# A change to a kernel

A Trainium2 kernel in raw Bass. Each change is traced through the code before it is run; then its result is given, and at the end why.

## The inputs

From the reference program:

~~~python
D_MODEL = 1024
BATCH = 1
SEQ = 128
DEPTH = 2
DEC_BATCH = 1
DEC_SEQ = 512
PAST_LEN = 128
GRID_W = 64
ML_HEADS = 4
ML_HEAD_DIM = 128
ML_WIDTH = ML_HEADS * ML_HEAD_DIM
ML_CHUNK = 64
CV_WIDTH = 512
CV_TAPS = 3
NA_HEADS = 8
NA_HEAD_DIM = 64
NA_WIDTH = NA_HEADS * NA_HEAD_DIM
NA_WIN_ROWS = 8
NA_WIN_COLS = 16
NA_QBLOCK = 16
NA_KBAND = 32
N_BRANCH = 3
N_EXPERTS = 16
EC_CAPACITY_FACTOR = 2
MOE_FF = 1024
ROPE_BASE = 10000.0
NORM_EPS = 1e-6
PROJ_SIZES = (ML_WIDTH, ML_WIDTH, ML_WIDTH, ML_WIDTH, 2 * ML_HEADS, 2 * ML_HEADS,
              CV_WIDTH, CV_WIDTH, CV_WIDTH, NA_WIDTH, NA_WIDTH, NA_WIDTH, N_BRANCH * D_MODEL)
PROJ_WIDTH = sum(PROJ_SIZES)
kernel_name = 'hybrid_mlstm_conv_natten_ec_diffusion_step'
~~~

The reference program's inputs, by name, type and shape:

~~~text
x_prompt: float32 [1, 128, 1024]
x_sample: float32 [1, 512, 1024]
c: float32 [1, 1024]
cache_ctx_k: float32 [1, 2, 128, 8, 64]
cache_ctx_v: float32 [1, 2, 128, 8, 64]
state_mlstm_c: float32 [1, 2, 2, 4, 128, 128]
state_mlstm_n: float32 [1, 2, 2, 4, 128]
state_mlstm_m: float32 [1, 2, 2, 4]
c_ctx: float32 [1024]
ada_w: float32 [2, 1024, 6144]
ada_b: float32 [2, 6144]
norm1_g: float32 [2, 1024]
norm2_g: float32 [2, 1024]
w_in: float32 [2, 1024, 8208]
b_in: float32 [2, 8208]
ml_fbias: float32 [2, 2, 4]
ml_out_g: float32 [2, 512]
cv_w: float32 [2, 3, 512]
na_q_g: float32 [2, 64]
na_k_g: float32 [2, 64]
na_rpb: float32 [2, 8, 15, 31]
w_pa: float32 [2, 512, 1024]
w_pb: float32 [2, 512, 1024]
w_pc: float32 [2, 512, 1024]
w_o: float32 [2, 1024, 1024]
w_router: float32 [2, 1024, 16]
w_gate: float32 [2, 16, 1024, 1024]
w_up: float32 [2, 16, 1024, 1024]
w_down: float32 [2, 16, 1024, 1024]
~~~

## The kernel

This version passes the check below. Parts that the changes do not touch are left out, as marked.

~~~python
import concourse.bass as bass
from concourse import mybir
from contextlib import ExitStack
import numpy as np
F32 = mybir.dt.float32
F32R = mybir.dt.float32r
ALU = mybir.AluOpType
ACT = mybir.ActivationFunctionType
AX = mybir.AxisListType
P = 128
D = 1024
KD = D // P
DEPTH = 2
TP, TS = 128, 512
T = TP + TS
HALF = T // 2
# ... lines 17 to 21 left out
WB = 512
KB = WB // P
# ... lines 24 to 41 left out
Q_BV = 98
NPRM = Q_BV + 2 * WB
B_MQ, B_MK, B_MO, B_CB, B_CC, B_CH, B_NQ, B_NK, B_GT = 0, 4, 12, 16, 20, 24, 28, 32, 40
K_ID, K_ONE, K_BLK, K_ROT, K_COS, K_SIN = 0, 128, 256, 384, 512, 1024
K_TRI, K_IOTA, K_SEL = 1536, 1792, 1856
NCONST = 1858
NSLOT = 4
CHUNK = 2048
# ... lines 50 to 56 left out
R_CONV = R_NV + 2
R_MERGE = R_CONV + 6
R_O = R_MERGE + 18
R_EXP = R_O + 4
EXP_CHUNKS = 12
FFN_CHUNKS = NE * EXP_CHUNKS
NW = 3
# ... lines 64 to 66 left out
assert MIX_SPLITS % 2 == 0
RING_LAYER = R_EXP + FFN_CHUNKS
assert ADA_FIRST == 2 * NSLOT and FFN_CHUNKS % NW == 0
# ... lines 70 to 72 left out
def ring_slot(l, q):
    return (l * RING_LAYER + q) % NSLOT
def ring_uses(l, q):
    return (l * RING_LAYER + q) // NSLOT
# ... lines 77 to 79 left out
assert ada_of(3 * KD - 1)[-1] == len(ADA_ALL) - 1
class Signal:
    def __init__(self, sem, per_layer, unit=1):
        self.sem, self.per_layer, self.unit = sem, per_layer, unit
    def at(self, l, k):
        return self.sem, (l * self.per_layer + k) * self.unit
def step_program(nc, xT, cond, const, prm, rowp, biasT, ckT, cv, c0, ada_w, w_in, w_pa, w_pb, w_pc,
                 w_o, w_router, w_gate, w_up, w_down, yT, new_k, new_v, new_cn, new_m, nv_dram, x_dram):
    with ExitStack() as ctx:
        def sb(name, shape, dtype=F32):
            return ctx.enter_context(nc.sbuf_tensor(name, shape, dtype))
        def signal(name, per_layer, unit=1):
            return Signal(ctx.enter_context(nc.semaphore(name)), per_layer, unit)
        def semaphore(name):
            return ctx.enter_context(nc.semaphore(name))
        ring = sb("ring", [P, NSLOT, CHUNK])
        w_hi = sb("w_hi", [P, 2, CHUNK], F32R)
        w_lo = sb("w_lo", [P, 2, CHUNK], F32R)
        with nc.sbuf_tensor("x", [P, KD, T], F32) as x:
            pass
        h_hi = sb("h_hi", [P, KD, T], F32R)
        with nc.sbuf_tensor("h", [P, KD, T], F32) as h:
            pass
        with nc.sbuf_tensor("w_third", [P, 2, CHUNK], F32R) as w_third:
            with nc.sbuf_tensor("act_row", [P, 2, 512], F32) as act_row:
                pass
        h_lo = sb("h_lo", [P, KD, T], F32R)
        cst = sb("cst", [P, NCONST])
        par = sb("par", [P, NPRM])
        rowpar = sb("rowpar", [8, 4])
        cond_in = sb("cond_in", [P, KD, 2])
        silu_c = sb("silu_c", [P, KD, 32])
        apar = sb("apar", [P, DEPTH, NADA])
# ... lines 113 to 127 left out
        ARENA, FF_REST = 21760, 1408
        arena_space = ExitStack()
        arena = arena_space.enter_context(nc.sbuf_tensor("arena", [P, ARENA], F32))
        arena_space.close()
        M_HI = 11520
        with ExitStack() as overlay:
# ... lines 134 to 139 stand in the diff
        xg_lo = sb("xg_lo", [P, KD, 4, CAP], F32R)
        act_hi = sb("act_hi", [P, KD, CAP], F32R)
# ... lines 142 to 144 left out
        scat_s = sb("scat_s", [P, TS], F32R)
# ... lines 146 to 148 left out
        FF_AT = ARENA - FF_REST
        ps = ctx.enter_context(nc.psum_tensor("ps", [P, 8, 512], F32))
        def view(at, *shape, store=arena, size=ARENA):
            n = int(np.prod(shape))
            assert at + n <= size
            a = store[:, at:at + n]
            if len(shape) == 1:
                return a
            names = "abcd"[:len(shape)]
            return a.rearrange("p (%s) -> p %s" % (" ".join(names), " ".join(names)),
                               **{c: s for c, s in zip(names, shape)})
        ident = cst[:, K_ID:K_ID + P]
        ones = cst[:, K_ONE:K_ONE + P]
        blkones = cst[:, K_BLK:K_BLK + P]
        rotate = cst[:, K_ROT:K_ROT + P]
        cosT = cst[:, K_COS:K_COS + TS]
        sinT = cst[:, K_SIN:K_SIN + TS]
# ... lines 166 to 175 left out
        Y_TOP = ARENA - KB * T
        y_ml = view(Y_TOP, KB, T)
        y_na = view(Y_TOP - KB * T, KB, T)
        y_cv = view(Y_TOP - 2 * KB * T, KB, T)
# ... lines 180 to 194 left out
        ktok = rstd[:, 0:WB].rearrange("p (a b) -> p a b", a=HM)
        qi = view(W_AT + 4096, 2, TS)
# ... lines 197 to 201 left out
        assert H_AT + HM * NTILE + 8 <= Y_TOP
        h_ml = view(Y_TOP, HM, NTILE, P)
# ... lines 204 to 210 left out
        vband = view(11264, 2, 2, WB)
        probT = view(13312, 2, NKEY)
        att_tok = rstd[:, 0:WB]
        NA_C = 14080
        cks = view(NA_C, KB, P)
        cvs = view(NA_C + 512, WB)
        nvp = view(NA_C + 1024, WB)
        nvst = view(NA_C + 1536, 2, WB)
        assert NA_C + 2560 <= Y_TOP - KB * T
        cc_t = view(0, KB, T)
# ... lines 221 to 226 stand in the diff
        def ff(at, *shape):
            return view(at, *shape, store=arena_rest, size=FF_REST)
# ... lines 229 to 241 left out
        xg_f = par[:, Q_BV:Q_BV + 2 * 4 * CAP].rearrange("p (a e c) -> p a e c", a=2, e=4)
        wra = par[:, Q_BV + 2 * 4 * CAP:Q_BV + 2 * 4 * CAP + 2 * KD * NE].rearrange("p (g k e) -> p g k e", g=2, k=KD)
        w_his = [w_hi[:, 0, :], w_hi[:, 1, :], w_third[:, 0, :]]
        w_los = [w_lo[:, 0, :], w_lo[:, 1, :], w_third[:, 1, :]]
        slot_landed = [semaphore(f"slot{s}_landed") for s in range(NSLOT)]
        slot_used = [semaphore(f"slot{s}_used") for s in range(NSLOT)]
# ... lines 248 to 266 left out
        h_split = signal("h_split", KD)
# ... lines 268 to 270 left out
        unit_full = signal("unit_full", 1)
# ... lines 272 to 309 left out
        yml_ready = signal("yml_ready", KB)
# ... lines 311 to 324 left out
        att_scaled = signal("att_scaled", 5)
        out_turned = signal("out_turned", 5)
# ... lines 327 to 333 stand in the diff
        tok_ps = signal("tok_ps", 10)
        tok_copied = signal("tok_copied", 10)
# ... lines 336 to 365 left out
        ff_hi_ready = signal("ff_hi_ready", FFN_CHUNKS)
# ... lines 367 to 375 left out
        pool_passed = semaphore("pool_passed")
# ... lines 377 to 393 left out
        U_GATE, U_ADA, U_Y = [], {}, []
# ... lines 395 to 409 left out
        unit_full.per_layer = full_before[-1]
        act_emptied.per_layer = act_before[-1]
        dve_emptied.per_layer = dve_before[-1]
        def bank(u):
            return 2 * ((u - U_WO) % 3) if U_WO <= u < U_WO + KD else 2 * (u % 4)
        def filled(l, u):
            return unit_full.at(l, full_before[u] + 1)
# ... lines 417 to 440 left out
        def ff_slot(l, g):
            return ring_slot(l, R_EXP + g)
        def ff_landed(l, g):
            return slot_landed[ff_slot(l, g)], (ring_uses(l, R_EXP + g) + 3) * 16
        def ff_lo_ready(l, g):
            return slot_used[ff_slot(l, g)], ring_uses(l, R_EXP + g) + 1
        def ff_hi_free(l, g):
            if g < 2:
                return hi_used[g], (l + 1) * (MIX_SPLITS // 2) + 1
            return ff_hi_used[g % NW].at(l, g // NW)
        def ff_lo_free(l, g):
            if g < 2:
                return lo_used[g], (l + 1) * (MIX_SPLITS // 2) + 1
            return ff_done[g % NW].at(l, g // NW)
# ... lines 455 to 458 left out
        def _(sp):
            def load(l, q, src):
                s = ring_slot(l, q)
                if l == 0 and q < NSLOT:
                    sp.wait_ge(ada_ps, ADA_FIRST - NSLOT + q + 1)
                else:
                    sp.wait_ge(slot_used[s], ring_uses(l, q))
                n = src.shape[2]
                dst = ring[:, s, 0:src.shape[1] * n].rearrange("p (k n) -> p k n", n=n)
                sp.dma_start(dst, src).then_inc(slot_landed[s], 16)
            def rows_of(w, c, n=CC):
                return w.rearrange("(k p) n -> p k n", p=P)[:, :, c:c + n]
            sp.dma_start(cond_in[:, :, :], cond.rearrange("(k p) c -> p k c", p=P)).then_inc(cond_loaded, 16)
            for n in range(ADA_FIRST):
                if n >= NSLOT:
                    sp.wait_ge(ada_ps, n - NSLOT + 1)
                sp.dma_start(ring[:, n % NSLOT, :].rearrange("p (k n) -> p k n", n=CC),
                             rows_of(ada_w[0, :, :], CC * n)).then_inc(slot_landed[n % NSLOT], 16)
            for l in range(DEPTH):
# ... lines 478 to 489 left out
                for b, w in enumerate((w_pa, w_pb, w_pc)):
                    for j in range(2):
                        first = R_MERGE + 6 * b + 3 * j
# ... lines 493 to 495 left out
                for j in range(4):
                    load(l, R_O + j, rows_of(w_o[l, :, :], CC * j))
                for e in range(NE):
                    for c, (w, kh, nh) in enumerate(expert_chunks):
                        load(l, R_EXP + EXP_CHUNKS * e + c,
                             rows_of(w[l, e, 512 * kh:512 * (kh + 1), :], 512 * nh, 512))
        @block.gpsimd
        def _(pool):
            def split(l, q0, count=2):
                first = SPLITS.index(q0)
                for si in range(first, first + count):
                    q, b = SPLITS[si], si % 2
                    s = ring_slot(l, q)
                    n = KD * GC if R_G <= q < R_G + 2 else CHUNK
                    pool.wait_ge(slot_landed[s], (ring_uses(l, q) + 3) * 16)
                    pool.wait_ge(hi_used[b], l * (MIX_SPLITS // 2) + si // 2 + 1)
                    pool.wait_ge(lo_used[b], l * (MIX_SPLITS // 2) + si // 2 + 1)
                    pool.sem_inc(pool_passed, 1)
                    pool.tensor_copy(w_hi[:, b, 0:n], ring[:, s, 0:n]).then_inc(hi_ready, 1)
# ... lines 515 to 520 stand in the diff
                if l:
                    pool.dma_start(x_dram, x[:, :, :]).then_inc(x_saved.sem, 16)
                pool.dma_start(par[:, :], prm[l, :, NADA:]).then_inc(params_in.sem, 16)
                pool.dma_start(rowpar[:, :], rowp[l, :, :]).then_inc(params_in.sem, 16)
                pool.dma_start(wr[:, :, :], w_router[l, :, :].rearrange("(k p) e -> p k e", p=P))\
                    .then_inc(params_in.sem, 16)
                pool.dma_start(c0x[:, :, 0:P], c0[l, :, :, :].rearrange("g d v -> d g v")).then_inc(params_in.sem, 16)
                split(l, R_MQ)
                split(l, R_G)
                split(l, R_MK)
                split(l, R_MV)
                pool.wait_ge(*rows_ready.at(l, 1))
                pool.sem_inc(pool_passed, 1)
# ... lines 534 to 537 left out
                pool.sem_inc(pool_passed, 1)
                pool.dma_start(new_cn[l, :, :, :].rearrange("g d v -> d g v"), cout).then_inc(state_out.sem, 16)
                pool.wait_ge(*nd_ready.at(l, 2 * HM))
                pool.sem_inc(pool_passed, 1)
# ... lines 542 to 546 left out
                for t in range(NTILE):
                    pool.wait_ge(*nv_staged.at(l, t + 1))
                    pool.sem_inc(pool_passed, 1)
                    if t == 0:
                        pool.wait_ge(*head_normed.at(l, 8))
                        pool.sem_inc(pool_passed, 1)
# ... lines 553 to 560 left out
                pool.sem_inc(pool_passed, 1)
# ... lines 562 to 569 left out
                for n in (2, 3):
                    pool.wait_ge(*att_ps.at(l, n))
                    pool.sem_inc(pool_passed, 1)
                    band_load(n)
                split(l, R_CONV + 2, SPLITS.index(R_O) + 2 - SPLITS.index(R_CONV + 2))
                pool.wait_ge(*filled(l, U_WO - 1))
                if l:
                    pool.wait_ge(*x_saved.at(l - 1, 1))
                pool.sem_inc(pool_passed, 1)
                pool.dma_start(x[:, :, :], x_dram if l else xT.rearrange("(k p) t -> p k t", p=P))\
                    .then_inc(x_back.sem, 16)
                split(l, R_O + 2)
                for t in range(NTILE):
                    pool.wait_ge(*tok_copied.at(l, 2 * t + 2))
                    pool.tensor_tensor(tok_lo[:, t, :], h_tok[:, t, :], tok_hi[:, t, :].bitcast(F32),
                                       ALU.subtract).then_inc(tok_low.sem, 1)
# ... lines 586 to 589 left out
            pool.wait_ge(*state_out.at(DEPTH - 1, 3))
            pool.wait_ge(*nv_stored[0].at(DEPTH - 1, 3))
# ... lines 592 to 607 stand in the diff
                    for k in range(nk):
                        last = pe.matmul(ps[:, bank(u) + half, 0:HALF], weights(k),
                                         acts(k)[:, half * HALF:(half + 1) * HALF],
                                         start=(k == 0), stop=(k == nk - 1))
                return last.then_inc(unit_full.sem, 1)
            def split_chunk(l, q, n=CC):
                si = SPLITS.index(q)
                s = ring_slot(l, q)
                pe.wait_ge(hi_ready, l * MIX_SPLITS + si + 1)
                pe.wait_ge(slot_used[s], ring_uses(l, q) + 1)
                return (si % 2,) + tuple(w[:, si % 2, 0:KD * n].rearrange("p (k n) -> p k n", n=n)
                                         for w in (w_hi, w_lo))
            def leave(b):
                pe.drain()
                pe.sem_inc(hi_used[b], 1)
                pe.sem_inc(lo_used[b], 1)
            def split_unit(l, u, hi, lo, f0, fresh=False, acts=(h_hi, h_lo)):
                if not U_WO <= u < U_WO + KD:
                    free_unit(l, u)
                elif u >= U_WO + 3:
                    pe.wait_ge(*emptied(l, u - 3))
                for half in range(2):
                    at = slice(half * HALF, (half + 1) * HALF)
                    for k in range(KD):
                        if fresh and half == 0:
                            pe.wait_ge(*h_split.at(l, k + 1))
                        for part, (w, a) in enumerate(((hi, acts[0]), (hi, acts[1]), (lo, acts[0]))):
                            last = pe.matmul(ps[:, bank(u) + half, 0:HALF], w[:, k, f0:f0 + P], a[:, k, at],
                                             start=(k == 0 and part == 0), stop=(k == KD - 1 and part == 2))
                return last.then_inc(unit_full.sem, 1)
            def project(l, q, us, fresh=False):
                for j in range(len(us) // 2):
                    b, hi, lo = split_chunk(l, q + j)
# ... lines 641 to 649 stand in the diff
                    if j == 0:
                        free_unit(l, u0 + t)
# ... lines 652 to 654 left out
                    at = slice(t * P, (t + 1) * P)
                    for k in range(KD):
                        for part, (a, w) in enumerate(((h_hi, hi), (h_lo, hi), (h_hi, lo))):
                            last = pe.matmul(ps[:, bank(u0 + t), j * CC:(j + 1) * CC], a[:, k, at], w[:, k, :],
                                             start=(k == 0 and part == 0), stop=(k == KD - 1 and part == 2))
                    if j == 1:
                        last.then_inc(unit_full.sem, 1)
                for b, _, _ in two.values():
                    leave(b)
            def rope_rows(l, u0, src, first):
                for i in range(HM):
                    free_unit(l, u0 + i)
                    pe.wait_ge(*emptied(l, u0 - HM + i))
                    pe.matmul(ps[:, bank(u0 + i), :], rotate, src[:, i, TP:T], start=True, stop=True)\
                        .then_inc(unit_full.sem, 1)
            def head_sums(l, u0, n0, lhs, tmp):
                for i in range(KB):
                    pe.wait_ge(*sq_ready.at(l, n0 + i + 1))
                    tile_unit(l, u0 + i, lambda k: lhs, lambda k: tmp[:, i, :], 1)
            def turn_heads(l):
                for hd in range(HM):
# ... lines 676 to 680 left out
                    last.then_inc(unit_full.sem, 1)
# ... lines 682 to 701 left out
            def ada_first():
                for n in range(ADA_FIRST):
                    s = n % NSLOT
                    pe.wait_ge(slot_landed[s], (n // NSLOT + 1) * 16)
# ... lines 706 to 800 left out
            def attention(l):
# ... lines 802 to 820 left out
                def turn(s, a):
                    if a >= 2:
                        pe.wait_ge(*act_turned.at(l, 2 * s + a - 1))
                    elif s:
                        pe.wait_ge(*dve_turned.at(l, 2 * (s - 1) + a + 1))
                        if a == 0 and s >= 3:
                            pe.wait_ge(*att_copied.at(l, (s - 1) // 2))
# ... lines 828 to 878 left out
                turn_out(4)
            def convolution(l):
# ... lines 881 to 893 stand in the diff
                            for f in range(2):
                                dt = 4 * j + 2 * g + f
                                i = b * KD + dt
                                split_unit(l, U_GATE[i], hi, lo, f * P)
                                ada = ada_of(i) if l == 0 else ()
# ... lines 899 to 911 stand in the diff
                def blank(b, n, **kw):
# ... lines 913 to 921 left out
                def products(k):
                    pe.wait_ge(*emptied(l, U_WO + k))
                    for t in range(NTILE):
                        pe.matmul(ps[:, 6, t * NE:(t + 1) * NE], x[:, k, t * P:(t + 1) * P],
                                  wra[:, min(t, 1), k, :], start=False, stop=False)
                    pe.wait_ge(*mixed_sq.at(l, k + 1))
                    for t in range(NTILE):
                        pe.matmul(ps[:, 7, t:t + 1], h[:, k, t * P:(t + 1) * P], ones[:, 0:1],
                                  start=False, stop=False)
# ... lines 931 to 933 left out
                for j in range(4):
                    b, hi, lo = split_chunk(l, R_O + j)
                    for f in range(2):
                        split_unit(l, U_WO + 2 * j + f, hi, lo, f * P, acts=(merged_hi, merged_lo))
# ... lines 938 to 947 stand in the diff
            def route(l):
# ... lines 949 to 966 left out
                pe.sem_inc(pe_passed, 1)
# ... lines 968 to 1032 left out
            def expert(l, e):
                quad, i = e // 4, e % 4
                for c, (w, kh, nh) in enumerate(expert_chunks):
# ... lines 1036 to 1053 left out
                    pe.wait_ge(*ff_hi_ready.at(l, g + 1))
# ... lines 1055 to 1060 left out
                    last.then_inc(ff_hi_used[g % NW].sem, 1)
                    pe.wait_ge(*ff_lo_ready(l, g))
# ... lines 1063 to 1065 left out
                    last.then_inc(ff_done[g % NW].sem, 1)
# ... lines 1067 to 1088 left out
            for b in range(2):
                pe.sem_inc(hi_used[b], 1)
                pe.sem_inc(lo_used[b], 1)
            pe.wait_ge(cond_ready, 1)
            pe.wait_ge(const_loaded, 16)
            for l in range(DEPTH):
# ... lines 1095 to 1110 left out
                pe.sem_inc(pe_passed, 1)
# ... lines 1112 to 1133 left out
                pe.wait_ge(*att_copied.at(l, 5))
# ... lines 1135 to 1151 left out
        def _(act):
            def gathered_hi(l, quad, dt):
# ... lines 1154 to 1158 left out
                for g, at in ((1, slice(0, CAP_S)), (0, slice(CAP_S, CAP))):
# ... lines 1160 to 1162 left out
                act.activation(xg_hi[:, dt, :, :], xg_f[:, dt % 2, :, :], ACT.Copy).then_inc(xg_hi_ready.sem, 1)
            def outputs(l, e, half):
                act.wait_ge(*chunk_done(l, EXP_CHUNKS * e + 10 + half))
                at = slice(half * 512, (half + 1) * 512)
                act.activation(y_hi[64 * (e % 2):64 * (e % 2) + CAP_S, at], ps[0:CAP_S, half, :], ACT.Copy)\
# ... lines 1168 to 1183 stand in the diff
                        half = (c - 5) // 4
                        act.wait_ge(*chunk_done(l, EXP_CHUNKS * e + 3 + 4 * half))
                        act.activation(silu_t[0:CAP, :], ps[0:CAP, 3 + 2 * half, :], ACT.Silu)\
                            .then_inc(silu_ready.sem, 1)
                    if c in (7, 10):
                        half = (c - 7) // 3
                        act.wait_ge(*actT_ps.at(l, 2 * e + half + 1))
                        act.activation(act_hi[:, 4 * half:4 * half + 4, :].rearrange("p f c -> p (f c)"),
                                       ps[:, 7, 0:4 * CAP], ACT.Copy).then_inc(actT_hi.sem, 1)
                    if c == 11 and i < 3:
                        act.wait_ge(*scat_ps.at(l, 3 * quad + i + 1))
                        if i == 1:
                            act.activation(scat_p, ps[:, 2, 0:TP], ACT.Copy).then_inc(scat_ready.sem, 1)
                        else:
                            act.activation(scat_s[:, :], ps[:, 2, :], ACT.Copy).then_inc(scat_ready.sem, 1)
# ... lines 1199 to 1211 left out
            def norm_x(l):
                act.wait_ge(*scale_ready.at(l, 1))
                for k in range(KD):
# ... lines 1215 to 1221 left out
                    act.activation(h_hi[:, k, :], h[:, k, :], ACT.Copy).then_inc(h_ready.sem, 1)
            def empty(l, u, out, bias, func=ACT.Identity, scale=1.0):
                act.wait_ge(*filled(l, u))
                return act.activation(cols(out), pair_ps(u), func, bias=bias, scale=scale)\
                    .then_inc(act_emptied.sem, 1)
            def empty_queries(l, u, out, bias):
                act.wait_ge(*filled(l, u))
# ... lines 1229 to 1239 left out
            def head_roots(l, u0, tmp, scale):
                for i in range(KB):
                    empty(l, u0 + i, tmp[:, i, :], eps[:, :], ACT.Sqrt, scale)
                    act.drain()
                    act.sem_inc(root_ready.sem, 1)
            def mlstm(l):
# ... lines 1246 to 1279 left out
                def copy_nums(s):
# ... lines 1281 to 1284 left out
                    act.activation(nums[hd % 2][:, 4 * d:4 * d + 4, :].rearrange("p (a b) c -> p a (b c)", a=2),
                                   ps[:, 6:8, 0:2 * VX], ACT.Copy).then_inc(num_copied.sem, 1)
# ... lines 1287 to 1314 left out
            def attention(l):
# ... lines 1316 to 1324 left out
                def copy(s, a):
                    w = TP if asteps[s][0] is None else NKEY
                    act.wait_ge(*turned.at(l, 4 * s + a + 1))
                    act.activation(probT[:, a, 0:w], ps[:, 4 + a, 0:w], ACT.Copy).then_inc(act_turned.sem, 1)
                act.wait_ge(*head_normed.at(l, 8))
                act.wait_ge(*yml_ready.at(l, KB))
                bias_load(0)
                bias_load(1)
                for s in range(10):
# ... lines 1334 to 1337 left out
                    exp(s, 1)
                    exp(s, 2)
# ... lines 1340 to 1345 stand in the diff
                act.dma_start(ada_slot[:, a % 2, :].rearrange("p (k n) -> p k n", n=CC),
                              ada_w[l, :, :].rearrange("(k p) n -> p k n", p=P)[:, :, CC * c:CC * (c + 1)])\
                    .then_inc(ada_landed[a % 2], 16)
            def ada_copy(n):
# ... lines 1350 to 1352 left out
                act.activation(mod_row(n), ps[:, ada_bank(n), 0:CC], ACT.Copy).then_inc(ada_copied, 1)
            act.dma_start(x[:, :, :], xT.rearrange("(k p) t -> p k t", p=P)).then_inc(x_loaded, 16)
            act.dma_start(cst[:, :], const).then_inc(const_loaded, 16)
# ... lines 1356 to 1359 left out
            for l in range(DEPTH):
# ... lines 1361 to 1382 left out
                act.activation(acol[:, :, :, :].rearrange("p a b c -> p (a b c)"), ps[:, 0, 0:80], ACT.Copy)
# ... lines 1384 to 1406 left out
                    empty(l, u_conv(i, 0), cc_t[:, i, :], bcol(B_CC + i))
                if l == 0:
# ... lines 1409 to 1415 stand in the diff
                    for n in ada_of(i) if l == 0 else ():
# ... lines 1417 to 1430 left out
                for n in range(2 * NTILE):
                    t, half = n // 2, n % 2
                    act.wait_ge(*tok_ps.at(l, n + 1))
                    at = slice(half * 512, (half + 1) * 512)
                    act.activation(tok_hi[:, t, at], ps[:, n % 4, :], ACT.Copy, scale=rcol[:, t:t + 1])
# ... lines 1436 to 1441 stand in the diff
                    expert(l, e)
# ... lines 1443 to 1446 left out
        def _(dve):
# ... lines 1448 to 1453 left out
            def rope(l, u0, dst):
                for i in range(HM):
                    dve.wait_ge(*filled(l, u0 + i))
                    dve.tensor_tensor(rope_tmp, ps[:, bank(u0 + i), :], sinT, ALU.mult).then_inc(dve_emptied.sem, 1)
# ... lines 1458 to 1461 left out
            def gate_rows(l):
# ... lines 1463 to 1465 left out
                dve.wait_ge(*filled(l, U_G))
# ... lines 1467 to 1469 left out
                dve.wait_ge(*filled(l, U_G + 1))
# ... lines 1471 to 1585 left out
            def heads_out(l):
                for hd in range(HM):
                    u = U_TURN + hd
                    dve.wait_ge(*emptied(l, U_MO + hd))
                    dve.wait_ge(*filled(l, u))
# ... lines 1591 to 1596 left out
                    dve.sem_inc(yml_ready.sem, 1)
# ... lines 1598 to 1604 left out
            def add_row_bias(l, u, out, at):
                dve.wait_ge(*filled(l, u))
                return dve.tensor_tensor(out, ps[:, bank(u), :], par[:, Q_BV + at:Q_BV + at + WB], ALU.add)
            def attention(l):
                def maxima(s):
# ... lines 1610 to 1615 left out
                    for a in range(4):
                        dve.wait_ge(*score_ps.at(l, 4 * s + a + 1))
                        dve.sem_inc(dve_passed, 1)
# ... lines 1619 to 1639 left out
                def copy_out(nb):
                    dve.wait_ge(*out_turned.at(l, nb + 1))
                    src = ps[:, 4, :].rearrange("p (j q) -> p j q", j=KB)
                    if nb == 0:
                        last = dve.tensor_copy(y_na[:, :, 0:TP], src)
                    else:
                        n = nb - 1
                        for j in range(KB):
                            last = dve.tensor_copy(
                                y_na[:, j, TP:T].rearrange("p (r c) -> p r c", c=GRID)[:, :, n * QB:(n + 1) * QB],
                                src[:, j, :].rearrange("p (r c) -> p r c", c=QB))
                    last.then_inc(att_copied.sem, 1)
                maxima(0)
                for s in range(10):
# ... lines 1654 to 1658 left out
                    copy(s, 3)
                    if s % 2 == 0 and s:
# ... lines 1661 to 1666 stand in the diff
                    dve.memset(u_pad[:, lo:lo + 1], 0.0)
                dve.memset(u_pad[:, TP + 1:TP + 2], 0.0)
                dve.memset(u_pad[:, T + 3:T + 4], 0.0)
                for j in range(2):
                    for f in range(2):
# ... lines 1672 to 1675 left out
                        dve.wait_ge(*filled(l, u))
# ... lines 1677 to 1692 left out
                    for f in range(2):
                        i = 2 * j + f
                        u = u_conv(i, 2)
                        dve.wait_ge(*filled(l, u))
                        dve.scalar_tensor_tensor(cols(y_cv[:, i, :]), pair_ps(u),
# ... lines 1698 to 1701 left out
                    dve.sem_inc(conv_done.sem, 2)
            def merge(l):
# ... lines 1704 to 1709 stand in the diff
                    dve.wait_ge(*filled(l, U_Y[i]))
                    out = merged[:, dt, :] if i < KD else prod_t
                    dve.tensor_tensor(cols(out), pair_ps(U_Y[i]), cols(gate_t[:, i % 2, :]), ALU.mult)\
# ... lines 1713 to 1717 left out
                    if i >= 2 * KD:
                        dve.tensor_copy(merged_hi[:, dt, :], merged[:, dt, :])
                        dve.drain()
                        dve.tensor_tensor(merged_lo[:, dt, :], merged[:, dt, :], merged_hi[:, dt, :].bitcast(F32),
                                          ALU.subtract)
                        dve.drain()
                    dve.sem_inc(merged_ready.sem, 1)
# ... lines 1725 to 1729 left out
            def mix_in(l):
# ... lines 1731 to 1735 left out
                for k in range(KD):
                    u = U_WO + k
                    b = bank(u)
                    dve.wait_ge(*filled(l, u))
# ... lines 1740 to 1745 left out
            def route(l):
# ... lines 1747 to 1761 left out
                dve.tensor_tensor(aff[:, :, :], aff[:, :, :], smax[:, :, None].to_broadcast([P, NTILE, NE]),
                                  ALU.subtract).then_inc(logit_shift.sem, 1)
# ... lines 1764 to 1790 left out
            def picks(l, quad):
                lat = [P, NTILE - 1, 4, CAP_S]
                con = [P, 4, 32]
                four = slice(4 * quad, 4 * quad + 4)
# ... lines 1795 to 1801 left out
            def gathered_lo(l, quad, dt):
                dve.wait_ge(*xg_hi_ready.at(l, KD * quad + dt + 1))
                dve.tensor_tensor(xg_lo[:, dt, :, :], xg_f[:, dt % 2, :, :], xg_hi[:, dt, :, :].bitcast(F32),
                                  ALU.subtract).then_inc(xg_ready.sem, 1)
            def output_lows(l, e, half):
                rows, at = slice(64 * (e % 2), 64 * (e % 2) + CAP_S), slice(half * 512, (half + 1) * 512)
                dve.wait_ge(*y_hi_ready.at(l, 2 * e + half + 1))
                dve.tensor_tensor(y_lo[rows, at], ps[0:CAP_S, half, :], y_hi[rows, at].bitcast(F32),
                                  ALU.subtract).then_inc(y_lo_ready.sem, 1)
# ... lines 1811 to 1816 left out
                last.then_inc(context_added.sem, 1)
            def add_latent(l, pair, dt):
# ... lines 1819 to 1834 stand in the diff
                        dve.wait_ge(*gate_ps.at(l, quad + 1))
                        dve.tensor_copy(gate_col[0:CAP, :], ps[0:CAP, 2, 0:4]).then_inc(gate_col_ready.sem, 1)
# ... lines 1837 to 1851 left out
                    if c in (7, 10):
                        half = (c - 7) // 3
                        dve.wait_ge(*actT_hi.at(l, 2 * e + half + 1))
                        at = slice(4 * half, 4 * half + 4)
                        dve.tensor_tensor(act_lo[:, at, :].rearrange("p f c -> p (f c)"), ps[:, 7, 0:4 * CAP],
                                          act_hi[:, at, :].rearrange("p f c -> p (f c)").bitcast(F32),
                                          ALU.subtract).then_inc(actT_ready.sem, 1)
# ... lines 1859 to 1882 left out
            for l in range(DEPTH):
# ... lines 1884 to 1893 left out
                dve.drain()
                for k in range(KD):
                    dve.wait_ge(*h_ready.at(l, k + 1))
                    dve.tensor_tensor(h_lo[:, k, :], h[:, k, :], h_hi[:, k, :].bitcast(F32), ALU.subtract)\
                        .then_inc(h_split.sem, 1)
                rope(l, U_RQ, mq)
                gate_rows(l)
                rope(l, U_RK, mk)
                for t in range(NTILE):
                    dve.wait_ge(*filled(l, U_MV + t))
                    dve.tensor_tensor(mvx[:, t, :, 0:P],
                                      ps[:, bank(U_MV + t), :].rearrange("p (h v) -> p h v", h=HM),
                                      par[:, Q_BV:Q_BV + WB].rearrange("p (h v) -> p h v", h=HM), ALU.add)\
# ... lines 1907 to 1913 left out
                for t in range(NTILE):
# ... lines 1915 to 1920 left out
                    add_row_bias(l, U_NV + t, out, WB).then_inc(dve_emptied.sem, 1)
                    dve.drain()
                    dve.sem_inc(nv_staged.sem, 1)
                for b in range(2):
                    dve.memset(bias_t[:, b, :, WINK:NKEY], 0.0)
# ... lines 1926 to 1936 stand in the diff
                for half in range(2):
# ... lines 1938 to 1942 left out
                dve.sem_inc(layer_x.sem, 1)
def constants():
    k = np.zeros((P, NCONST), np.float32)
# ... lines 1946 to 1949 left out
    half = 32
    freqs = (np.float32(10000.0) ** (-np.arange(half, dtype=np.float32) / np.float32(half))).astype(np.float32)
    t = np.arange(TS)
    for b, pos in enumerate(((t // GRID).astype(np.float32), (t % GRID).astype(np.float32))):
        ang = freqs[:, None] * pos[None, :]
        for s in range(2):
            at = 64 * b + 32 * s
            k[at:at + 32, K_COS:K_COS + TS] = np.cos(ang)
            k[at:at + 32, K_SIN:K_SIN + TS] = np.sin(ang)
# ... lines 1959 to 2015 left out
        aps.append(nc.dram_tensor(n, s, mybir.dt.float32, kind="ExternalOutput").ap())
# ... lines 2017 to 2027 left out
~~~

## The check

Each version is built for the chip and then run in the instruction-level simulator with its race detector on. The run must end, and the outputs must be finite and agree with the reference within bounds. A version can fail by a data race, a semaphore race, a deadlock, NaN or inf, wrong values, a read of memory that it has not written, or a refusal by the build. The simulator fills memory that was never written with NaN and refuses most reads of bytes that still belong to an earlier tile.

## Change 1, to the kernel above

~~~diff
--- before.py
+++ after.py
@@ -134,6 +134,8 @@
             merged_lo = overlay.enter_context(nc.sbuf_tensor("merged_lo", [P, KD, T], F32R))
             overlay.enter_context(nc.sbuf_tensor("overlay_gap", [P, M_HI - KD * T], F32))
             merged_hi = overlay.enter_context(nc.sbuf_tensor("merged_hi", [P, KD, T], F32R))
+        with nc.sbuf_tensor("arena_r", [P, ARENA], F32R) as arena_r:
+            pass
         tok_hi = sb("tok_hi", [P, NTILE, D], F32R)
         tok_lo = sb("tok_lo", [P, NTILE, D], F32R)
         xg_hi = sb("xg_hi", [P, KD, 4, CAP], F32R)
@@ -221,6 +223,10 @@
         u_pad = view(2560, T + 4)
         conv_t = view(2560 + T + 4, 2, T)
         merged = view(0, KD, T)
+        branch_y = (y_ml, y_cv, y_na)
+        branch_hi = tuple(view(at, KB, T, store=arena_r) for at in (M_HI, Y_TOP, Y_TOP))
+        branch_lo = tuple(view(at, KB, T, store=arena_r) for at in (Y_TOP, Y_TOP - 2 * KB * T, Y_TOP - KB * T))
+        assert M_HI + KB * T <= Y_TOP - 2 * KB * T
         prod_t = view(5120, T)
         gate_t = view(5120 + T, 2, T)
         assert 5120 + 3 * T <= 7040 and M_HI + KD * T <= Y_TOP - KB * T
@@ -327,7 +333,10 @@
         att_copied = signal("att_copied", 5)
         cc_ready = signal("cc_ready", KB)
         conv_done = signal("conv_done", KB)
-        gate_ready = signal("gate_ready", 24)
+        branch_hi_ready = signal("branch_hi_ready", 3 * KB)
+        branch_ready = signal("branch_ready", 3 * KB)
+        wp_ready = signal("wp_ready", 6)
+        wp_used = signal("wp_used", 6)
         merged_ready = signal("merged_ready", 24)
         mixed_sq = signal("mixed_sq", KD)
         wra_ready = signal("wra_ready", 1)
@@ -515,6 +524,23 @@
                     pool.drain()
                     pool.tensor_tensor(w_lo[:, b, 0:n], ring[:, s, 0:n], w_hi[:, b, 0:n].bitcast(F32),
                                        ALU.subtract).then_inc(slot_used[s], 1)
+                    if R_MERGE <= q < R_O and (q - R_MERGE) % 3 == 0:
+                        split_branch(l, (q - R_MERGE) // 3)
+            def split_branch(l, n):
+                q = R_MERGE + 3 * n + 1
+                s = ring_slot(l, q)
+                pool.wait_ge(slot_landed[s], (ring_uses(l, q) + 3) * 16)
+                if n == 0:
+                    pool.wait_ge(*h_split.at(l, KD))
+                else:
+                    pool.wait_ge(*wp_used.at(l, n))
+                pool.sem_inc(pool_passed, 1)
+                pool.tensor_copy(w_third[:, 0, :], ring[:, s, :])
+                pool.drain()
+                pool.tensor_tensor(w_third[:, 1, :], ring[:, s, :], w_third[:, 0, :].bitcast(F32),
+                                   ALU.subtract).then_inc(wp_ready.sem, 1)
+                pool.drain()
+                pool.sem_inc(slot_used[s], 1)
             for l in range(DEPTH):
                 pool.dma_start(apar[:, l, :], prm[l, :, 0:NADA]).then_inc(apar_loaded, 16)
             for l in range(DEPTH):
@@ -592,16 +618,26 @@
             pool.wait_ge(*newk_out.at(DEPTH - 1, 1))
         @block.tensor
         def _(pe):
-            def chunk(l, q, n):
-                s = ring_slot(l, q)
-                pe.wait_ge(slot_landed[s], (ring_uses(l, q) + 3) * 16)
-                return s, ring[:, s, :].rearrange("p (k n) -> p k n", n=n)
             def free_unit(l, u):
                 v = u - 4
                 while l and v >= 0 and units[v] == "ada":
                     v -= 4
                 if v >= 0:
                     pe.wait_ge(*emptied(l, v))
+            def branch_unit(l, b, i):
+                u = U_Y[i]
+                free_unit(l, u)
+                f = slice(i % 4 * P, (i % 4 + 1) * P)
+                w = [w_third[:, part, :].rearrange("p (k n) -> p k n", k=KB) for part in range(2)]
+                for half in range(2):
+                    at = slice(half * HALF, (half + 1) * HALF)
+                    for k in range(KB):
+                        if i % KD == 0 and half == 0:
+                            pe.wait_ge(*branch_ready.at(l, KB * b + k + 1))
+                        for part, (a, y) in enumerate(((w[0], branch_hi[b]), (w[0], branch_lo[b]), (w[1], branch_hi[b]))):
+                            last = pe.matmul(ps[:, bank(u) + half, 0:HALF], a[:, k, f], y[:, k, at],
+                                             start=(k == 0 and part == 0), stop=(k == KB - 1 and part == 2))
+                last.then_inc(unit_full.sem, 1)
             def tile_unit(l, u, weights, acts, nk):
                 free_unit(l, u)
                 for half in range(2):
@@ -641,9 +677,6 @@
                     for f in range(2):
                         split_unit(l, us[2 * j + f], hi, lo, f * P, fresh=fresh and j == 0 and f == 0)
                     leave(b)
-            def release(s):
-                pe.drain()
-                pe.sem_inc(slot_used[s], 1)
             def project_tokens(l, q, u0):
                 two = {}
                 for t, j in [(t, 0) for t in range(4)] + [(t, 1) for t in range(4)] + [(4, 0), (4, 1)]:
@@ -881,13 +914,7 @@
                 for j in range(2):
                     project(l, R_CONV + 3 * j, [U_CV + 6 * j + v for v in range(6)])
             def merge(l):
-                for b, y in enumerate((y_ml, y_cv, y_na)):
-                    if b == 0:
-                        pe.wait_ge(*yml_ready.at(l, KB))
-                    if b == 1:
-                        pe.wait_ge(*conv_done.at(l, KB))
-                    if b == 2:
-                        pe.wait_ge(*att_copied.at(l, 5))
+                for b in range(3):
                     for j in range(2):
                         for g in range(2):
                             half, hi, lo = split_chunk(l, R_MERGE + 6 * b + 3 * j + 2 * g)
@@ -899,13 +926,13 @@
                                 for n in ada[:1]:
                                     ada_later(n)
                                 if dt % 4 == 0:
-                                    sp, wp = chunk(l, R_MERGE + 6 * b + 3 * j + 1, 512)
-                                tile_unit(l, U_Y[i], lambda k: wp[:, k, dt % 4 * P:(dt % 4 + 1) * P],
-                                          lambda k: y[:, k, :], KB)
+                                    pe.wait_ge(*wp_ready.at(l, 2 * b + j + 1))
+                                branch_unit(l, b, i)
                                 for n in ada[1:]:
                                     ada_later(n)
                             leave(half)
-                        release(sp)
+                        pe.drain()
+                        pe.sem_inc(wp_used.sem, 1)
                 if l == 0:
                     ada_turn(len(ADA_ALL) - 1)
             def mix_out(l):
@@ -938,10 +965,9 @@
                         if j == 0 and f == 0:
                             pe.wait_ge(*wra_ready.at(l, 1))
                             shifts()
-                        if 2 * j + f >= 2:
-                            products(2 * j + f - 2)
+                        else:
+                            products(2 * j + f - 1)
                     leave(b)
-                products(KD - 2)
                 products(KD - 1)
                 blank(6, NTILE * NE, start=False, stop=True)
                 blank(7, 8 + 2 * NE, start=False, stop=True).then_inc(logit_ps.sem, 1)
@@ -1168,16 +1194,18 @@
                     .then_inc(y_hi_ready.sem, 1)
                 act.activation(y_p[32 * (e % 4):32 * (e % 4) + CAP_P, at], ps[CAP_S:CAP, half, :], ACT.Copy)\
                     .then_inc(y_p_ready.sem, 1)
+            def high(l, g):
+                act.wait_ge(*ff_landed(l, g))
+                if g != 2 or l:
+                    act.wait_ge(*ff_hi_free(l, g))
+                if g >= NW:
+                    act.wait_ge(*ff_lo_ready(l, g - NW))
+                act.activation(w_his[g % NW], ring[:, ff_slot(l, g), :], ACT.Copy).then_inc(ff_hi_ready.sem, 1)
             def expert(l, e):
                 quad, i = e // 4, e % 4
                 for c in range(EXP_CHUNKS):
-                    g = EXP_CHUNKS * e + c
-                    act.wait_ge(*ff_landed(l, g))
-                    if g != 2 or l:
-                        act.wait_ge(*ff_hi_free(l, g))
-                    if g >= NW:
-                        act.wait_ge(*ff_lo_ready(l, g - NW))
-                    act.activation(w_his[g % NW], ring[:, ff_slot(l, g), :], ACT.Copy).then_inc(ff_hi_ready.sem, 1)
+                    if EXP_CHUNKS * e + c >= NW:
+                        high(l, EXP_CHUNKS * e + c)
                     if e and c < 2:
                         outputs(l, e - 1, c)
                     if c in (5, 9):
@@ -1340,6 +1368,15 @@
                     copy(s, 0)
                     exp(s, 3)
                     copy(s, 1)
+            def branch_highs(l, b):
+                if b == 0:
+                    act.wait_ge(*att_copied.at(l, 5))
+                if b == 1:
+                    act.wait_ge(*conv_done.at(l, KB))
+                if b:
+                    act.wait_ge(*filled(l, U_Y[KD * b - 1]))
+                for k in range(KB):
+                    act.activation(branch_hi[b][:, k, :], branch_y[b][:, k, :], ACT.Copy).then_inc(branch_hi_ready.sem, 1)
             def ada_load(n):
                 l, c = ADA_ALL[n]
                 a = n - ADA_FIRST
@@ -1409,7 +1446,10 @@
                     act.wait_ge(*att_copied.at(l, 5))
                     for n in range(ADA_FIRST, ADA_FIRST + 2):
                         ada_load(n)
+                branch_highs(l, 0)
                 for i in range(3 * KD):
+                    if i in (KD, 2 * KD):
+                        branch_highs(l, i // KD)
                     if i >= 2:
                         act.wait_ge(*merged_ready.at(l, i - 1))
                     empty(l, U_GATE[i], gate_t[:, i % 2, :], bcol(B_GT + i), ACT.Sigmoid)
@@ -1436,6 +1476,8 @@
                     act.activation(h_tok[:, t, at], ps[:, n % 4, :], ACT.Copy, scale=rcol[:, t:t + 1])
                     act.drain()
                     act.sem_inc(tok_copied.sem, 1)
+                for g in range(NW):
+                    high(l, g)
                 for dt in range(KD):
                     gathered_hi(l, 0, dt)
                 for e in range(NE):
@@ -1661,6 +1703,11 @@
                         copy_out(s // 2 - 1)
                 scale(4)
                 copy_out(4)
+            def branch_lows(l, b):
+                for k in range(KB):
+                    dve.wait_ge(*branch_hi_ready.at(l, KB * b + k + 1))
+                    dve.tensor_tensor(branch_lo[b][:, k, :], branch_y[b][:, k, :], branch_hi[b][:, k, :].bitcast(F32),
+                                      ALU.subtract).then_inc(branch_ready.sem, 1)
             def convolution(l):
                 dve.wait_ge(*newk_out.at(l, 1))
                 for lo in (0, TP + 2):
@@ -1704,6 +1751,8 @@
                 for i in range(3 * KD):
                     dt = i % KD
                     ada = ada_of(i) if l == 0 else ()
+                    if i in (KD, 2 * KD):
+                        branch_lows(l, i // KD)
                     if ada and i:
                         mod_add(ada[0] - 1)
                     dve.wait_ge(*emptied(l, U_GATE[i]))
@@ -1819,16 +1868,18 @@
                 dve.wait_ge(*spread_ps.at(l, KD * pair + dt + 1))
                 dve.scalar_tensor_tensor(x[:, dt, TP:T], ps[:, dt % 2, :], mod[:, l, 40 + dt, 1:2], x[:, dt, TP:T],
                                          ALU.mult, ALU.add).then_inc(x_added.sem, 1)
+            def low(l, g):
+                dve.wait_ge(*ff_hi_ready.at(l, g + 1))
+                if g != 2 or l:
+                    dve.wait_ge(*ff_lo_free(l, g))
+                s = ff_slot(l, g)
+                dve.tensor_tensor(w_los[g % NW], ring[:, s, :], w_his[g % NW].bitcast(F32),
+                                  ALU.subtract).then_inc(slot_used[s], 1)
             def expert(l, e):
                 quad, i = e // 4, e % 4
                 for c in range(EXP_CHUNKS):
-                    g = EXP_CHUNKS * e + c
-                    dve.wait_ge(*ff_hi_ready.at(l, g + 1))
-                    if g != 2 or l:
-                        dve.wait_ge(*ff_lo_free(l, g))
-                    s = ff_slot(l, g)
-                    dve.tensor_tensor(w_los[g % NW], ring[:, s, :], w_his[g % NW].bitcast(F32),
-                                      ALU.subtract).then_inc(slot_used[s], 1)
+                    if EXP_CHUNKS * e + c >= NW:
+                        low(l, EXP_CHUNKS * e + c)
                     if e and c < 2:
                         output_lows(l, e - 1, c)
                     if i == 0 and c == 2:
@@ -1926,11 +1977,14 @@
                 dve.drain()
                 attention(l)
                 convolution(l)
+                branch_lows(l, 0)
                 merge(l)
                 mix_in(l)
                 route(l)
                 picks(l, 0)
                 for dt in range(KD):
+                    if dt in (0, 3, 6):
+                        low(l, dt // 3)
                     gathered_lo(l, 0, dt)
                 for e in range(NE):
                     expert(l, e)
~~~

### Trace

**Step 1. Hunks in order.**
- `arena_r`: an F32R tensor of ARENA columns, allocated where the overlay stack closed.
- `branch_hi`, `branch_lo`: views in `arena_r` at 11520, Y_TOP and below.
- Signals: `gate_ready` goes; `branch_hi_ready`, `branch_ready` (12 per layer), `wp_ready`, `wp_used` (6 per layer) come.
- Pool: `split_branch` writes both halves of `w_third` from a ring slot, then increments `slot_used[s]`.
- PE: `chunk` and `release` go; `branch_unit` does three F32R products per k.
- PE `merge`: three waits go; PE now waits for `wp_ready` and `branch_ready`, and increments `wp_used`.
- PE `mix_out`: `products` runs one unit earlier.
- ACT: `high` is factored out and g = 0..2 are hoisted; `branch_highs` is added.
- DVE: `branch_lows` is added; `low` is factored out and g = 0..2 hoisted.

**Step 2. Arena offsets.** KB*T = 4*640 = 2560 and ARENA = 21760. So `y_ml` is 19200..21760, `y_na` 16640..19200, `y_cv` 14080..16640. `branch_hi[0]` is 11520..14080, and `branch_hi[1]` and `[2]` are both 19200. `branch_lo` is in place over `y_ml`, `y_cv`, `y_na`. The assertion 11520+2560 <= 14080 holds with equality. Each low is an elementwise subtract onto its own source, so element order is preserved.

**Step 3. Reuse of 19200.** Does `branch_hi[1]` overwrite `branch_lo[0]` while PE reads it? ACT runs `act.wait_ge(*filled(l, U_Y[KD * b - 1]))`, which is `U_Y[7]` for b=1. That increment sits on the last matmul of branch 0, and matmuls complete in program order. For b=2 it is `U_Y[15]`. Reuse is ordered.

**Step 4. First write at 11520.** `vband` (11264..13312) and `probT` (13312..14080) lie there. `branch_highs(l, 0)` waits `att_copied.at(l, 5)`, after the last output of attention was transposed and copied, so both are dead. `merged_hi` (11520..16640) is written only for i >= 16 after `filled(l, U_Y[i])`, by when branches 0 and 1 are finished. No conflict.

**Step 5. Removed PE waits.** `yml_ready`, `conv_done`, `att_copied` were guards on reading y. PE now waits `branch_ready.at(l, KB*b+k+1)`: values 1..4 for b=0, 5..8, then 9..12. ACT waits att_copied and conv_done; the DVE `yml_ready` increment precedes ACT's `attention`, which waits for `yml_ready.at(l, KB)`. Covered.

**Step 6. Semaphores and slots for the wp chunk.** n = 0..5 has q = R_MERGE+3n+1, the odd chunk of each three. `wp_ready` reaches 6l+n+1, and PE waits 2b+j+1, the same. `wp_used.at(l, n)` asks for n earlier finishes. `slot_used[s]` still gets one increment for that use, now from Pool after a drain. Balanced.

**Step 7. Which bytes are `w_third`?** The allocation lines are consecutive:
`with nc.sbuf_tensor("h", [P, KD, T], F32) as h: pass`, then
`with nc.sbuf_tensor("w_third", [P, 2, CHUNK], F32R) as w_third:` with `act_row` nested, then
`h_lo = sb("h_lo", [P, KD, T], F32R)`.
Each `with` releases its space on exit. So `h`, the pair `w_third`+`act_row`, and `h_lo` start at one address. Sizes are 5120 columns, 4096+1024 = 5120, and 5120. Thus `w_third` is the first 4096 columns of `h_lo`: rows k = 0..5 in full (3840) and 256 columns of k = 6. The same pattern gives `h_hi` the bytes of `x`, which the `x_dram` save and the reload after `filled(l, U_WO - 1)` bear out.

**Step 8. Is `h_lo` dead when `split_branch` writes?** Before the change `w_third` served the FFN chunks alone, through `w_his[2]` and `w_los[2]`. Now Pool writes it just after the R_MERGE split. In `merge`, PE still runs `split_unit(l, U_GATE[i], hi, lo, f * P)` with the default `acts=(h_hi, h_lo)`, for i = 0..23. Part 1 of each k reads `a = h_lo[:, k, at]`. So `h_lo` is live to gate 23.

**Step 9. Does a wait close it at n = 0?** Pool's waits are `slot_landed[s]` and `h_split.at(l, KD)`. The latter says that DVE has finished reading `h` and writing `h_lo`; it says nothing about PE's reads. Before them, the R_MERGE split waited `hi_used[b]` and `lo_used[b]`, which cover a use two splits back. The conv chunk just before may still be multiplied with `h_lo`. More directly, gate units 0 and 1 run from the R_MERGE split itself: PE needs `hi_ready` and `slot_used` for that split, and `hi_ready` is incremented even before Pool's low subtract. Gate 0's `h_lo` reads therefore have no order against `pool.tensor_copy(w_third[:, 0, :], ring[:, s, :])`. PE waits `wp_ready` only after gate 0, before `branch_unit`, so nothing makes Pool wait for gate 0.

**Step 10. Could they be ordered on some schedule?** If Pool came after gate 0, gates 1..23 would still multiply split weights where `h_lo` stood, giving wrong sums. At n = 1 Pool waits `wp_used.at(l, 1)`, reached after gate 3; gate 4 then reads while Pool rewrites. The hazard repeats for every n.

**Step 11. Products shift.** With `products(2j+f-1)`, k runs 0..6 in the loop and 7 after it: all eight once. Product k waits `emptied(l, U_WO+k)` and `mixed_sq.at(l, k+1)`; unit k is already filled. Units occupy banks 0..5 and products 6 and 7. No hang is visible.

**Step 12. Hoisted `high` and `low`.** ACT does g = 0,1,2 once and the loop starts at NW = 3. DVE does lows at dt 0, 3, 6, giving g 0, 1, 2. PE order is unchanged. g = 2 at l = 0 follows the last `tok_ps` wait on ACT. The exact `h_tok` placement is in left-out lines, so nothing is claimed of it.

**Step 13. Merge deadlock.** ACT at i = 8 waits `filled(U_Y[7])`; PE needs earlier units emptied and branch 0's data, both earlier on ACT and DVE. DVE's lows at i = 8 wait those highs. The chain advances.

**Step 14. Forecast.** The overlap of `w_third` and `h_lo` is certain from the allocation order. The unordered Pool write against PE's matmul reads is met in layer 0, at the first merge chunk, before outputs are compared. Corrupted gate sums would be the symptom on a chip. The version should be stopped for a data race.

Verdict before the run: it fails with a data race (chance of passing: 3 in 100).

### Result

The version failed with a data race.

~~~text
RaceCondition: Single-core race (core 0)
WRITE(w_third) without proper synchronization with prior op READ(h_lo) which is PE instruction #2646, but this WRITE is only synchronized with PE instructions through #2644.
Prior Instruction I-4901 :  PE Matmult out=[dt.float32@ps_set+2048:[[4096, 128], [1, 320]]] in=[dt.float32r@h_lo_set:[[5120, 128], [1, 320]], dt.float32r@w_hi_set+2048:[[4096, 128], [1, 128]]] start_tensor_calc=False stop_tensor_calc=False tile_size=(128, 128) tile_position=(0, 0) 
Current Instruction I-1225 :  PL TensorCopy out=[dt.float32r@w_third_set:[[4096, 128], [1, 2048]]] in=[dt.float32@ring_set+6144:[[8192, 128], [1, 2048]]] 
~~~

## Trying a fix

Steps 7 to 9 found this: Pool's I-1225 writes `w_third` over `h_lo`, read by PE's #2646 (I-4901), while Pool is ordered only through #2644. A wait cannot save live bytes, so the branch chunks join `SPLITS` and use `w_hi` and `w_lo`.

~~~diff
--- before.py
+++ after.py
@@ -64,4 +64,7 @@
 SPLITS = list(range(R_MQ, R_MERGE)) + [R_MERGE + 3 * (g // 2) + 2 * (g % 2) for g in range(12)] \
     + list(range(R_O, R_O + 4))
+MIX_SPLITS = len(SPLITS)
+SPLITS = [r for q in SPLITS
+          for r in ((q, q + 1) if R_MERGE <= q < R_O and (q - R_MERGE) % 3 == 0 else (q,))]
 MIX_SPLITS = len(SPLITS)
 assert MIX_SPLITS % 2 == 0
@@ -336,6 +339,4 @@
         branch_hi_ready = signal("branch_hi_ready", 3 * KB)
         branch_ready = signal("branch_ready", 3 * KB)
-        wp_ready = signal("wp_ready", 6)
-        wp_used = signal("wp_used", 6)
         merged_ready = signal("merged_ready", 24)
         mixed_sq = signal("mixed_sq", KD)
@@ -525,21 +526,4 @@
                     pool.tensor_tensor(w_lo[:, b, 0:n], ring[:, s, 0:n], w_hi[:, b, 0:n].bitcast(F32),
                                        ALU.subtract).then_inc(slot_used[s], 1)
-                    if R_MERGE <= q < R_O and (q - R_MERGE) % 3 == 0:
-                        split_branch(l, (q - R_MERGE) // 3)
-            def split_branch(l, n):
-                q = R_MERGE + 3 * n + 1
-                s = ring_slot(l, q)
-                pool.wait_ge(slot_landed[s], (ring_uses(l, q) + 3) * 16)
-                if n == 0:
-                    pool.wait_ge(*h_split.at(l, KD))
-                else:
-                    pool.wait_ge(*wp_used.at(l, n))
-                pool.sem_inc(pool_passed, 1)
-                pool.tensor_copy(w_third[:, 0, :], ring[:, s, :])
-                pool.drain()
-                pool.tensor_tensor(w_third[:, 1, :], ring[:, s, :], w_third[:, 0, :].bitcast(F32),
-                                   ALU.subtract).then_inc(wp_ready.sem, 1)
-                pool.drain()
-                pool.sem_inc(slot_used[s], 1)
             for l in range(DEPTH):
                 pool.dma_start(apar[:, l, :], prm[l, :, 0:NADA]).then_inc(apar_loaded, 16)
@@ -625,9 +609,9 @@
                 if v >= 0:
                     pe.wait_ge(*emptied(l, v))
-            def branch_unit(l, b, i):
+            def branch_unit(l, b, i, wb):
                 u = U_Y[i]
                 free_unit(l, u)
                 f = slice(i % 4 * P, (i % 4 + 1) * P)
-                w = [w_third[:, part, :].rearrange("p (k n) -> p k n", k=KB) for part in range(2)]
+                w = [t[:, wb, :].rearrange("p (k n) -> p k n", k=KB) for t in (w_hi, w_lo)]
                 for half in range(2):
                     at = slice(half * HALF, (half + 1) * HALF)
@@ -927,11 +911,10 @@
                                     ada_later(n)
                                 if dt % 4 == 0:
-                                    pe.wait_ge(*wp_ready.at(l, 2 * b + j + 1))
-                                branch_unit(l, b, i)
+                                    wp = split_chunk(l, R_MERGE + 6 * b + 3 * j + 1)[0]
+                                branch_unit(l, b, i, wp)
                                 for n in ada[1:]:
                                     ada_later(n)
                             leave(half)
-                        pe.drain()
-                        pe.sem_inc(wp_used.sem, 1)
+                        leave(wp)
                 if l == 0:
                     ada_turn(len(ADA_ALL) - 1)
@@ -1477,8 +1460,10 @@
                     act.drain()
                     act.sem_inc(tok_copied.sem, 1)
-                for g in range(NW):
+                for g in range(2):
                     high(l, g)
                 for dt in range(KD):
                     gathered_hi(l, 0, dt)
+                    if dt == 2:
+                        high(l, 2)
                 for e in range(NE):
                     expert(l, e)
~~~

Per three chunks the buffers run A, B, A, then B, A, B; each waits for the use two splits back, already left by PE. Six more splits keep MIX_SPLITS even, provided left-out code takes it as len(SPLITS). `high(l, 2)` also overwrites `w_third` bytes, and where `h_tok` lies is in left-out lines, so as a precaution it now follows `gathered_hi`, before DVE's `low` at dt 6. Hidden users of `SPLITS` and masked faults in the change remain the risk. Chance of passing: 77 in 100.

The patched version passed the check.

The pass confirms that the branch chunks can use `w_hi` and `w_lo`, and supports the guess about left-out `SPLITS`; no chip ran it. The fault is cured. "already left by PE" holds when PE asks for the chunk, not always when Pool reaches its wait: the second gate chunk's split must await `leave(half)` of the first, whereas change 1 could split it into the other buffer meanwhile. Moving `high(l, 2)`, which rests on a guess about `h_tok`, was not tested alone and may add needless order.

## Why change 1 failed

The rule that decides the case is stated by the message: a write must be ordered after earlier reads of the same bytes. Before the change, `w_third` held only FFN chunks, written once the gates were done with `h_lo`.

A chip would meet the fault too: the Trainium skill's architecture page calls unsynchronised access to the same memory a real hazard. By the code, even an ordered overwrite would spoil the later gates.

The trace in hindsight. The forecast was right. Step 7 recounts correctly: 6 * 640 = 3840, plus 256 gives 4096. Steps 8 and 9 decided it. Step 9 called gates 0 and 1 the more direct case, but also named "The conv chunk just before", which is likely the reported reader, since the message's `w_hi_set+2048` is buffer 1 and the `R_MERGE` split, at an even place of `SPLITS`, fills buffer 0. Step 10's repeats for later n were not run. Step 4's end of `probT` at 14080 rests on the unprinted `NKEY`, and step 13 on the unprinted unit order. The patched version keeps the arena reuse, the earlier `products` and the hoisted `high` for g = 0 and 1, which settles those doubts for the simulator. It moves `high` for g = 2, so step 12's open point about `h_tok` stays open.

To carry over. When a scratch buffer is put to use in an earlier phase, work out from the allocation order which tensors share its bytes, and find a wait that orders its first write after the last read of each, not merely after their writes. Where a sharing tensor is still needed during that phase, a wait alone will not do: the buffer needs other bytes, or the tensor must be saved and restored.
